# A change to a kernel

A Trainium2 kernel in Tile. Each change is traced through the code before it is run; then its result is given, and at the end why.

## The inputs

From the reference program:

~~~python
D_MODEL = 1024
BATCH = 1
SEQ = 2048
DEPTH = 1
HEAD_DIM = 64
HEADS_PER_GROUP = 8
DILATION_GROUPS = ((128, 1), (512, 4), (2048, 16))
N_GROUPS = len(DILATION_GROUPS)
ATTN_QKV_WIDTH = N_GROUPS * HEADS_PER_GROUP * HEAD_DIM
ATTN_OUT_WIDTH = HEADS_PER_GROUP * HEAD_DIM
BAND_BLOCK = 128
ROPE_THETA = 10000.0
LRU_WIDTH = 1024
LRU_BLOCKS = 16
LRU_BLOCK_WIDTH = LRU_WIDTH // LRU_BLOCKS
CONV_WIDTH = 4
LRU_C = 8.0
N_BRANCHES = 2
SPLIT_SIZES = (ATTN_QKV_WIDTH, ATTN_QKV_WIDTH, ATTN_QKV_WIDTH, ATTN_OUT_WIDTH,
               LRU_WIDTH, LRU_WIDTH, N_BRANCHES * D_MODEL)
IN_WIDTH = sum(SPLIT_SIZES)
SPLIT_POINTS = [int(v) for v in np.cumsum(SPLIT_SIZES)[:-1]]
DEEPNORM_ALPHA = (2.0 * DEPTH) ** 0.25
DEEPNORM_BETA = (8.0 * DEPTH) ** -0.25
LN_EPS = 1e-5
NEG_INF = -1e30
kernel_name = "hybrid_dilated_attn_rglru_deepnorm"
~~~

The reference program's inputs, by name, type and shape:

~~~text
x: float32 [1, 2048, 1024]
w_in: float32 [1, 1024, 9216]
b_in: float32 [1, 9216]
conv_w: float32 [1, 4, 1024]
conv_b: float32 [1, 1024]
lru_wr: float32 [1, 16, 64, 64]
lru_br: float32 [1, 1024]
lru_wi: float32 [1, 16, 64, 64]
lru_bi: float32 [1, 1024]
lru_lambda: float32 [1, 1024]
w_attn_proj: float32 [1, 512, 1024]
w_lru_proj: float32 [1, 1024, 1024]
w_out: float32 [1, 1024, 1024]
b_out: float32 [1, 1024]
ln_gain: float32 [1, 1024]
ln_bias: float32 [1, 1024]
~~~

## The kernel

This version passes the check below.

~~~python
from contextlib import ExitStack
import concourse.bass as bass
import concourse.tile as tile
from concourse import mybir
from concourse.masks import make_identity
from concourse._compat import with_exitstack
F32 = mybir.dt.float32
F32R = mybir.dt.float32r
AF = mybir.ActivationFunctionType
ALU = mybir.AluOpType
PSUM = bass.MemoryType.PSUM
DRAM = bass.MemoryType.DRAM
P = 128
S = 2048
D = 1024
KT = 8
NCH = 4
CH = 512
HP = 4
NEG = 1e30
ALPHA = 2.0 ** 0.25
EPS = 1e-5
FT_Q, FT_K, FT_V = 0, 12, 24
FT_GA, FT_U, FT_GL, FT_MA, FT_MB = 36, 40, 48, 56, 64
@with_exitstack
def hybrid_block_kernel(ctx: ExitStack, tc: tile.TileContext, a: dict, out: bass.AP):
    nc = tc.nc
    sp, act, dve, pool, pe = nc.sync, nc.scalar, nc.vector, nc.gpsimd, nc.tensor
    def flat(t):
        return t.bitcast(F32)
    dram = ctx.enter_context(tc.tile_pool(name="dram", bufs=1, space=DRAM))
    ga_scr = dram.tile([4 * P, S], F32, name="ga_scr")
    o_scr = [dram.tile([S, HP * 132], F32, name=f"o_scr{g}") for g in range(3)]
    at_scr = dram.tile([4 * P, S], F32, name="at_scr")
    hb_scr = dram.tile([D, S], F32, name="hb_scr")
    mg_scr = dram.tile([2 * D, S], F32, name="mg_scr")
    me_scr = dram.tile([D, S], F32, name="me_scr")
    cst = ctx.enter_context(tc.tile_pool(name="cst", bufs=1))
    ident = cst.tile([P, P], F32, name="ident")
    make_identity(nc, ident)
    mask = cst.tile([P, 256], F32, name="mask")
    pool.memset(mask, 0.0)
    pool.affine_select(out=mask[:, 0:P], in_=mask[:, 0:P], pattern=[[1, P]],
                       compare_op=ALU.is_ge, fill=NEG, base=0, channel_multiplier=-1)
    pool.affine_select(out=mask[:, P:256], in_=mask[:, P:256], pattern=[[-1, P]],
                       compare_op=ALU.is_ge, fill=NEG, base=0, channel_multiplier=1)
    b72 = cst.tile([P, 72], F32, name="b72")
    sp.dma_start(b72, a["b_in"])
    bh = cst.tile([P, 72], F32, name="bh")
    dve.tensor_scalar(out=bh, in0=b72, scalar1=0.5, scalar2=None, op0=ALU.mult)
    bq = cst.tile([P, 12], F32, name="bq")
    dve.tensor_scalar(out=bq, in0=b72[:, 0:12], scalar1=-0.125, scalar2=None, op0=ALU.mult)
    lr = cst.tile([P, 8, 8], F32, name="lr")
    sp.dma_start(lr, a["lru_vec"])
    brh = cst.tile([P, 2, 8], F32, name="brh")
    dve.tensor_scalar(out=brh, in0=lr[:, 5:7, :], scalar1=0.5, scalar2=None, op0=ALU.mult)
    sp2 = cst.tile([P, 8], F32, name="sp2")
    def softplus():
        lam = lr[:, 7, :]
        t = [cst.tile([P, 8], F32, name=f"spt{i}") for i in range(4)]
        dve.tensor_scalar(out=t[0], in0=lam, scalar1=-1.0, scalar2=None, op0=ALU.mult)
        dve.tensor_tensor(out=t[1], in0=lam, in1=t[0], op=ALU.min)
        act.activation(t[1], t[1], AF.Exp)
        dve.tensor_scalar(out=t[2], in0=t[1], scalar1=2.0, scalar2=None, op0=ALU.add)
        dve.reciprocal(out=t[2], in_=t[2])
        dve.tensor_tensor(out=t[1], in0=t[1], in1=t[2], op=ALU.mult)
        dve.tensor_tensor(out=t[2], in0=t[1], in1=t[1], op=ALU.mult)
        dve.tensor_scalar(out=t[3], in0=t[2], scalar1=1.0 / 17, scalar2=1.0 / 15, op0=ALU.mult, op1=ALU.add)
        for c in (13, 11, 9, 7, 5, 3, 1):
            dve.tensor_tensor(out=t[3], in0=t[3], in1=t[2], op=ALU.mult)
            dve.tensor_scalar(out=t[3], in0=t[3], scalar1=1.0 / c, scalar2=None, op0=ALU.add)
        dve.tensor_tensor(out=t[3], in0=t[3], in1=t[1], op=ALU.mult)
        dve.tensor_scalar(out=t[0], in0=t[0], scalar1=0.0, scalar2=2.0, op0=ALU.max, op1=ALU.mult)
        dve.scalar_tensor_tensor(out=sp2, in0=t[3], scalar=4.0, in1=t[0], op0=ALU.mult, op1=ALU.add)
    softplus()
    X = ctx.enter_context(tc.tile_pool(name="X", bufs=32))
    w_p = ctx.enter_context(tc.tile_pool(name="w_p", bufs=3))
    rs_p = ctx.enter_context(tc.tile_pool(name="rs_p", bufs=3))
    def big(shape, dt, name):
        return X.tile(shape, dt, name=name, tag="X")
    st12 = ctx.enter_context(ExitStack())
    at_p = st12.enter_context(tc.tile_pool(name="at_p", bufs=1))
    st_ps = ctx.enter_context(ExitStack())
    ps = st_ps.enter_context(tc.tile_pool(name="ps", bufs=2, space=PSUM))
    xh, xl = {}, {}
    def load_x(c, kp):
        h = big([P, 2, CH], F32R, f"xh{c}{kp}")
        l = big([P, 2, CH], F32R, f"xl{c}{kp}")
        j = 4 * c + kp
        r = at_p.tile([P, 2, CH], F32, tag=("q", "k", "cos", "sin")[j % 4], name=f"xr{c}{kp}")
        sp.dma_start(r, a["xT"][:, 2 * kp:2 * kp + 2, c * CH:(c + 1) * CH])
        for k in range(2):
            act.activation(h[:, k], r[:, k], AF.Copy)
            dve.tensor_tensor(out=l[:, k], in0=r[:, k], in1=flat(h[:, k]), op=ALU.subtract)
            xh[c, 2 * kp + k] = h[:, k]
            xl[c, 2 * kp + k] = l[:, k]
    W = {}
    def prep_w(f, half):
        r = w_p.tile([P, 4, P], F32, tag="wr", name=f"wr{f}_{half}")
        sp.dma_start(r, a["w_in"][f, :, 4 * half:4 * half + 4, :])
        h = w_p.tile([P, 4, P], F32R, tag="wh", name=f"wh{f}_{half}")
        l = w_p.tile([P, 4, P], F32R, tag="wl", name=f"wl{f}_{half}")
        act.activation(h, r, AF.Copy)
        pool.tensor_tensor(out=l, in0=r, in1=flat(h), op=ALU.subtract)
        W[f, half] = (h, l)
    order = []
    jobs = {"n": 0}
    late = []
    def defer(lag, fn):
        late.append((jobs["n"] + lag, fn))
    def run_late(final=False):
        while late and (final or late[0][0] <= jobs["n"]):
            late.pop(0)[1]()
    def job(f, c, evac, between=None):
        jobs["n"] += 1
        acc = ps.tile([P, CH], F32, tag="pj", name=f"pj{f}_{c}")
        n = 0
        for half in range(2):
            wh, wl = W[f, half]
            for k in range(4):
                kk = 4 * half + k
                for w, xx in ((wh, xh), (wh, xl), (wl, xh)):
                    pe.matmul(acc, w[:, k, :], xx[c, kk], start=(n == 0), stop=(n == 23))
                    n += 1
                    if n % 8 == 0:
                        if between:
                            between()
                        if n == 8:
                            run_late()
        evac(acc, f, c)
    def rs(name):
        return rs_p.tile([P, CH], F32, tag="rs", name=name)
    def evac_ga(acc, f, c):
        i = f - FT_GA
        t, g = rs(f"gat{i}{c}"), rs(f"gag{i}{c}")
        act.activation(t, acc, AF.Tanh, scale=0.5, bias=bh[:, f:f + 1])
        dve.tensor_scalar(out=g, in0=acc, scalar1=0.5, scalar2=bh[:, f:f + 1], op0=ALU.mult, op1=ALU.add)
        dve.scalar_tensor_tensor(out=g, in0=t, scalar=1.0, in1=g, op0=ALU.add, op1=ALU.mult)
        act.dma_start(ga_scr[i * P:(i + 1) * P, c * CH:(c + 1) * CH], g)
    def evac_mg(acc, f, c):
        i = f - FT_MA
        t = rs(f"mg{i}{c}")
        act.activation(t, acc, AF.Tanh, scale=0.5, bias=bh[:, f:f + 1])
        act.dma_start(mg_scr[i * P:(i + 1) * P, c * CH:(c + 1) * CH], t)
    prep_w(FT_GA, 0)
    load_x(0, 0)
    load_x(0, 1)
    prep_w(FT_GA, 1)
    for j in range(2, 4 * NCH):
        load_x(*divmod(j, 4))
    seq = [FT_GA + i for i in range(4)]
    for hp in range(HP):
        for g in range(3):
            seq += [FT_Q + 4 * g + hp, FT_K + 4 * g + hp, FT_V + 4 * g + hp]
        seq.append(FT_MA + hp)
    for i in range(8):
        seq += [FT_U + i, FT_GL + i]
        seq.append(FT_MA + 4 + i)
    seq += [FT_MB + 4 + i for i in range(4)]
    nxt = {f: (seq[i + 1] if i + 1 < len(seq) else None) for i, f in enumerate(seq)}
    def run_tile(f, evac, between=None):
        for c in range(NCH):
            if c == 2 and nxt[f] is not None:
                prep_w(nxt[f], 0)
            if c == 3 and nxt[f] is not None:
                prep_w(nxt[f], 1)
            job(f, c, evac, between)
    for i in range(4):
        run_tile(FT_GA + i, evac_ga)
    cos = at_p.tile([P, S], F32, tag="cos", name="cos")
    sin = at_p.tile([P, S], F32, tag="sin", name="sin")
    sp.dma_start(cos, a["cos"])
    sp.dma_start(sin, a["sin"])
    qT = at_p.tile([P, S], F32, tag="q", name="qT")
    kT = at_p.tile([P, S], F32, tag="k", name="kT")
    vv = at_p.tile([P, 16, 130], F32, tag="v", name="vv")
    dve.memset(vv[:, :, 0:1], 1.0)
    dve.memset(vv[:, :, 129:130], 1.0)
    cur = {"g": 0}
    tog = {"n": 0}
    def copy_ps(dst, src):
        tog["n"] += 1
        if tog["n"] % 2:
            act.activation(dst, src, AF.Copy)
        else:
            dve.tensor_copy(dst, src)
    def evac_qk(acc, f, c):
        g = cur["g"]
        isq = f < FT_K
        raw, sw = rs(f"raw{f}_{c}"), rs(f"sw{f}_{c}")
        if isq:
            act.activation(raw, acc, AF.Identity, scale=-0.125, bias=bq[:, f:f + 1])
        else:
            act.activation(raw, acc, AF.Identity, bias=b72[:, f:f + 1])
        for b in range(4):
            sp.dma_start(sw[32 * b:32 * b + 32], raw[32 * (b ^ 1):32 * (b ^ 1) + 32])
        cs = slice(c * CH, (c + 1) * CH)
        dve.tensor_tensor(out=raw, in0=raw, in1=cos[:, cs], op=ALU.mult)
        pool.tensor_tensor(out=sw, in0=sw, in1=sin[:, cs], op=ALU.mult)
        dst = (qT if isq else kT)[:, cs]
        dve.tensor_tensor(out=dst, in0=raw, in1=sw, op=ALU.add)
    def evac_v(acc, f, c):
        g = cur["g"]
        vt = rs(f"vt{f}_{c}")
        if g == 2:
            act.activation(vt.rearrange("p (r i) -> p i r", r=16), acc.rearrange("p (i r) -> p i r", r=16),
                           AF.Identity, bias=b72[:, f:f + 1])
        else:
            act.activation(vt, acc, AF.Identity, bias=b72[:, f:f + 1])
        tp = ps.tile([P, 4, P], F32, tag="t", name=f"vtp{f}_{c}", bufs=3)
        for b in range(4):
            if g == 1:
                src = vt.rearrange("p (j r) -> p r j", r=4)[:, b, :]
            else:
                src = vt[:, b * P:(b + 1) * P]
            pe.transpose(tp[:, b, :], src, ident)
        if g < 2:
            copy_ps(vv[:, 4 * c:4 * c + 4, 1:129], tp)
        else:
            for r4 in range(4):
                copy_ps(vv[32 * c:32 * c + 32].rearrange("p (q r) f -> p q r f", r=4)[:, :, r4, 1:129],
                        tp[32 * r4:32 * r4 + 32])
    def attention(hp, g):
        st = {}
        def lhs(t, h, n):
            hs = slice(h * 64, h * 64 + 64)
            if g == 0:
                return t[hs, n * P:(n + 1) * P]
            if g == 1:
                c, r = divmod(n, 4)
                return t[hs, c * CH:(c + 1) * CH].rearrange("p (j r) -> p r j", r=4)[:, r, :]
            return t[hs].rearrange("p (i r) -> p r i", r=16)[:, n, :]
        def prev(n):
            if g == 0:
                return n - 1 if n >= 1 else None
            if g == 1:
                return n - 4 if n >= 4 else None
            return None
        def step_s(n):
            pv = prev(n)
            lo = 0 if pv is not None else P
            s = [ps.tile([P, 256], F32, tag="s", name=f"s{hp}{g}_{n}_{h}", bufs=3) for h in range(2)]
            if n % 2 == 0:
                st["o"] = at_p.tile([P, 2, 132], F32, tag="osb", name=f"osb{hp}{g}_{n}", bufs=2)
            osb = st["o"]
            for h in range(2):
                q = lhs(qT, h, n)
                if pv is None:
                    k = lhs(kT, h, n)
                elif g == 0:
                    k = kT[h * 64:h * 64 + 64, (n - 1) * P:(n + 1) * P]
                else:
                    c, r = divmod(n, 4)
                    k = kT[h * 64:h * 64 + 64, (c - 1) * CH:(c + 1) * CH].rearrange("p (j r) -> p r j", r=4)[:, r, :]
                pe.matmul(s[h][:, lo:256], q, k, start=True, stop=True)
            p = at_p.tile([P, 2, 256], F32, tag="p", name=f"p{hp}{g}_{n}", bufs=3)
            for h in range(2):
                m = osb[:, n % 2, 130 + h:131 + h]
                dve.tensor_tensor_reduce(out=p[:, h, lo:256], in0=s[h][:, lo:256], in1=mask[:, lo:256],
                                         scale=1.0, scalar=3e38, op0=ALU.add, op1=ALU.min, accum_out=m)
                act.activation(p[:, h, lo:256], p[:, h, lo:256], AF.Exp, scale=-1.0, bias=m)
            st["p", n] = (p, lo, osb)
        def step_t(n):
            p, lo, osb = st["p", n]
            pt = ps.tile([P, 4, P], F32, tag="t", name=f"pt{hp}{g}_{n}", bufs=3)
            ptb = at_p.tile([P, 4, P], F32, tag="pt", name=f"ptb{hp}{g}_{n}", bufs=2)
            for h in range(2):
                for x in range(lo // P, 2):
                    pe.transpose(pt[:, 2 * h + x, :], p[:, h, x * P:(x + 1) * P], ident)
            if lo == 0:
                copy_ps(ptb, pt)
            else:
                copy_ps(ptb.rearrange("p (h x) f -> p h x f", x=2)[:, :, 1, :],
                        pt.rearrange("p (h x) f -> p h x f", x=2)[:, :, 1, :])
            st["t", n] = ptb
        def step_v(n):
            p, lo, osb = st.pop(("p", n))
            ptb = st.pop(("t", n))
            o = ps.tile([P, 130], F32, tag="t", name=f"o{hp}{g}_{n}", bufs=3)
            pv = prev(n)
            for h in range(2):
                for x in range(lo // P, 2):
                    kb = n if x else pv
                    pe.matmul(o[:, h * 65:h * 65 + 65], ptb[:, 2 * h + x, :], vv[:, kb, h * 65:h * 65 + 65],
                              start=(x == lo // P), stop=(x == 1))
            copy_ps(osb[:, n % 2, 0:130], o)
            if n % 2:
                dst = o_scr[g][:, hp * 132:(hp + 1) * 132]
                if g == 0:
                    dst = dst[(n - 1) * P:(n + 1) * P].rearrange("(b q) f -> q b f", b=2)
                elif g == 1:
                    c, r = divmod(n - 1, 4)
                    dst = dst[c * CH:(c + 1) * CH].rearrange("(q r) f -> q r f", r=4)[:, r:r + 2]
                else:
                    dst = dst.rearrange("(q r) f -> q r f", r=16)[:, n - 1:n + 1]
                sp.dma_start(dst, osb)
        for n in range(18):
            if n < 16:
                step_s(n)
            if 1 <= n <= 16:
                step_t(n - 1)
            if n >= 2:
                step_v(n - 2)
            yield
    pend = []
    def make_between():
        def between():
            if not pend:
                return
            it = pend[0]
            it[1] += 1
            want = it[2][min(it[1], len(it[2])) - 1]
            while it[3] < want:
                it[3] += 1
                try:
                    next(it[0])
                except StopIteration:
                    pend.pop(0)
                    return
        return between
    between = make_between()
    def drain():
        while pend:
            for _ in pend.pop(0)[0]:
                pass
    for hp in range(HP):
        for g in range(3):
            cur["g"] = g
            run_tile(FT_Q + 4 * g + hp, evac_qk, between)
            drain()
            run_tile(FT_K + 4 * g + hp, evac_qk, between)
            if g == 2:
                run_tile(FT_V + 4 * g + hp, evac_v, between)
                pend.append([attention(hp, g), 0, [min(19, 2 * (i + 1)) for i in range(12)], 0])
                run_tile(FT_MA + hp, evac_mg, between)
            else:
                f = FT_V + 4 * g + hp
                sched = []
                cum = [3, 6, 9, 11, 13, 15, 19]
                last = 0
                for v in cum:
                    for j in range(3):
                        sched.append(last + (v - last) * (j + 1) // 3)
                    last = v
                for c in range(NCH):
                    if c == 2:
                        prep_w(nxt[f], 0)
                    if c == 3:
                        prep_w(nxt[f], 1)
                    job(f, c, evac_v, between)
                    if c == 0:
                        pend.append([attention(hp, g), 0, sched, 0])
    drain()
    def lru_weights(f):
        r = rs_p.tile([P, 2, P], F32, tag="rs", name=f"gwr{f}")
        sp.dma_start(r[:, 0, :], a["wr"][f])
        sp.dma_start(r[:, 1, :], a["wi"][f])
        h = at_p.tile([P, 2, P], F32R, tag="osb", name=f"gwh{f}", bufs=2)
        l = at_p.tile([P, 2, P], F32R, tag="osb", name=f"gwl{f}", bufs=2)
        act.activation(h, r, AF.Copy)
        dve.tensor_tensor(out=l, in0=r, in1=flat(h), op=ALU.subtract)
        return [(h[:, j], l[:, j]) for j in range(2)]
    hst = {}
    def tmp(tag, name, bufs=1, dt=F32):
        return at_p.tile([P, CH], dt, tag=tag, name=name, bufs=bufs)
    def evac_u(acc, f, c):
        i = f - FT_U
        if c == 0:
            hst["ub"] = at_p.tile([P, S + 4], F32, tag="v", name=f"ub{i}")
            dve.memset(hst["ub"][:, 0:3], 0.0)
            hst["gw"] = lru_weights(i)
            hst["h"] = at_p.tile([P, S], F32, tag="q", name=f"h{i}")
        ub, h = hst["ub"], hst["h"]
        act.activation(ub[:, 3 + c * CH:3 + (c + 1) * CH], acc, AF.Identity, bias=b72[:, f:f + 1])
        nm = f"{i}_{c}"
        v = tmp("p", "v" + nm, 3)
        o = c * CH
        dve.tensor_scalar(out=v, in0=ub[:, o:o + CH], scalar1=lr[:, 0, i:i + 1], scalar2=lr[:, 4, i:i + 1],
                          op0=ALU.mult, op1=ALU.add)
        for j in range(1, 4):
            dve.scalar_tensor_tensor(out=v, in0=ub[:, o + j:o + j + CH], scalar=lr[:, j, i:i + 1], in1=v,
                                     op0=ALU.mult, op1=ALU.add)
        vhl = at_p.tile([P, 2, CH], F32R, tag="sin", name="vhl" + nm)
        vh, vl = vhl[:, 0], vhl[:, 1]
        act.activation(vh, v, AF.Copy)
        dve.tensor_tensor(out=vl, in0=v, in1=flat(vh), op=ALU.subtract)
        gw = hst["gw"]
        defer(1, lambda: lru_b(i, c, v, vh, vl, gw, h))
    def lru_b(i, c, v, vh, vl, gw, h):
        nm = f"{i}_{c}"
        o = c * CH
        t = []
        for j in range(2):
            g = ps.tile([P, CH], F32, tag="s", name=f"g{j}{nm}", bufs=3)
            wh, wl = gw[j]
            pe.matmul(g, wh, vh, start=True, stop=False)
            pe.matmul(g, wh, vl, start=False, stop=False)
            pe.matmul(g, wl, vh, start=False, stop=True)
            tt = tmp("pt", f"t{j}{nm}", 2)
            act.activation(tt, g, AF.Tanh, scale=0.5, bias=brh[:, j, i:i + 1])
            t.append(tt)
        tr, ti = t
        dve.scalar_tensor_tensor(out=ti, in0=ti, scalar=1.0, in1=v, op0=ALU.add, op1=ALU.mult)
        act.activation(tr, tr, AF.Tanh, scale=sp2[:, i:i + 1], bias=sp2[:, i:i + 1])
        q = v
        dve.tensor_scalar(out=q, in0=tr, scalar1=1.0, scalar2=None, op0=ALU.add)
        dve.reciprocal(out=q, in_=q)
        act.activation(tr, tr, AF.Sqrt)
        dve.tensor_tensor(out=tr, in0=tr, in1=q, op=ALU.mult)
        dve.tensor_tensor(out=tr, in0=tr, in1=ti, op=ALU.mult)
        dve.tensor_scalar(out=q, in0=q, scalar1=2.0, scalar2=-1.0, op0=ALU.mult, op1=ALU.add)
        dve.tensor_tensor_scan(out=h[:, o:o + CH], data0=q, data1=tr,
                               initial=(0.0 if c == 0 else h[:, o - 1:o]), op0=ALU.mult, op1=ALU.add)
    def evac_gl(acc, f, c):
        i = f - FT_GL
        h = hst["h"]
        o = c * CH
        t, g = rs(f"glt{i}{c}"), rs(f"glg{i}{c}")
        act.activation(t, acc, AF.Tanh, scale=0.5, bias=bh[:, f:f + 1])
        dve.tensor_scalar(out=g, in0=acc, scalar1=0.5, scalar2=bh[:, f:f + 1], op0=ALU.mult, op1=ALU.add)
        dve.scalar_tensor_tensor(out=g, in0=t, scalar=1.0, in1=g, op0=ALU.add, op1=ALU.mult)
        pool.tensor_tensor(out=g, in0=g, in1=h[:, o:o + CH], op=ALU.mult)
        pool.dma_start(hb_scr[i * P:(i + 1) * P, o:o + CH], g)
    def combine(tt):
        rows = slice(tt * P, (tt + 1) * P)
        oc = at_p.tile([P, 3, 4, 132], F32, tag="k", name=f"oc{tt}", bufs=1)
        for g in range(3):
            sp.dma_start(oc[:, g], o_scr[g][rows].rearrange("t (h f) -> t h f", h=4))
        ga = at_p.tile([P, 4, P], F32, tag="cos", name=f"ga{tt}")
        sp.dma_start(ga, ga_scr.rearrange("(h p) t -> p h t", p=P)[:, :, rows])
        mm = oc[:, :, :, 130:132]
        M = at_p.tile([P, 4, 2], F32, tag="cM", name=f"cM{tt}", bufs=1)
        E = at_p.tile([P, 3, 4, 2], F32, tag="cE", name=f"cE{tt}", bufs=1)
        L = at_p.tile([P, 3, 4, 2], F32, tag="cL", name=f"cL{tt}", bufs=1)
        dve.tensor_tensor(out=M, in0=mm[:, 0], in1=mm[:, 1], op=ALU.min)
        dve.tensor_tensor(out=M, in0=M, in1=mm[:, 2], op=ALU.min)
        for g in range(3):
            dve.tensor_tensor(out=E[:, g], in0=M, in1=mm[:, g], op=ALU.subtract)
        act.activation(E, E, AF.Exp)
        for g in range(3):
            dve.tensor_tensor(out=L[:, g, :, 0:1], in0=E[:, g, :, 0:1], in1=oc[:, g, :, 0:1], op=ALU.mult)
            dve.tensor_tensor(out=L[:, g, :, 1:2], in0=E[:, g, :, 1:2], in1=oc[:, g, :, 129:130], op=ALU.mult)
        dve.tensor_tensor(out=M, in0=L[:, 0], in1=L[:, 1], op=ALU.add)
        dve.tensor_tensor(out=M, in0=M, in1=L[:, 2], op=ALU.add)
        dve.reciprocal(out=M, in_=M)
        for g in range(3):
            dve.tensor_tensor(out=E[:, g], in0=E[:, g], in1=M, op=ALU.mult)
            ov = oc[:, g, :, 1:129].rearrange("p h (e d) -> p h e d", e=2)
            pool.tensor_tensor(out=ov, in0=ov, in1=E[:, g].unsqueeze(3).broadcast_to([P, 4, 2, 64]), op=ALU.mult)
        ov = [oc[:, g, :, 1:129] for g in range(3)]
        pool.tensor_tensor(out=ov[0], in0=ov[0], in1=ov[1], op=ALU.add)
        pool.tensor_tensor(out=ov[0], in0=ov[0], in1=ov[2], op=ALU.add)
        def fin():
            tp = ps.tile([P, 4, P], F32, tag="t", name=f"ctp{tt}", bufs=3)
            for h in range(4):
                pe.transpose(tp[:, h, :], oc[:, 0, h, 1:129], ident)
            dve.tensor_tensor(out=ga, in0=ga, in1=tp, op=ALU.mult)
            sp.dma_start(at_scr.rearrange("(h p) t -> p h t", p=P)[:, :, rows], ga)
        defer(3, fin)
    for i in range(8):
        run_tile(FT_U + i, evac_u)
        combine(2 * i)
        run_tile(FT_GL + i, evac_gl)
        combine(2 * i + 1)
        run_tile(FT_MA + 4 + i, evac_mg)
    run_late(True)
    st12.close()
    X2 = ctx.enter_context(tc.tile_pool(name="X2", bufs=12))
    def big2(shape, dt, name):
        return X2.tile(shape, dt, name=name, tag="X2")
    HH = {}
    def load_h(c, k):
        j = 12 * c + k
        t = (big2 if j % 20 < 12 else big)([P, 2, CH], F32R, f"h{c}_{k}")
        r = w_p.tile([P, CH], F32, tag="wr", name=f"hraw{c}_{k}")
        src = at_scr[k * P:(k + 1) * P] if k < 4 else hb_scr[(k - 4) * P:(k - 3) * P]
        sp.dma_start(r, src[:, c * CH:(c + 1) * CH])
        act.activation(t[:, 0], r, AF.Copy)
        dve.tensor_tensor(out=t[:, 1], in0=r, in1=flat(t[:, 0]), op=ALU.subtract)
        HH[c, k] = t
    FW = {}
    def prep_fw(f):
        wa = big([P, 2, 4, P], F32R, f"wa{f}")
        wl = [big([P, 2, 4, P], F32R, f"wl{f}{j}") for j in range(2)]
        for j, w in enumerate([wa] + wl):
            r = rs(f"fwr{f}{j}").rearrange("p (k f) -> p k f", f=P)
            sp.dma_start(r, a["w_f1"][f, :, 4 * j:4 * j + 4, :])
            act.activation(w[:, 0], r, AF.Copy, scale=0.5)
            dve.scalar_tensor_tensor(out=w[:, 1], in0=r, scalar=0.5, in1=flat(w[:, 0]), op0=ALU.mult, op1=ALU.subtract)
            for k in range(4):
                FW[f, 4 * j + k] = (w[:, 0, k, :], w[:, 1, k, :])
    WO = {}
    def prep_wo(k):
        h, l = big([P, D], F32R, f"woh{k}"), big([P, D], F32R, f"wol{k}")
        for j in range(2):
            cs = slice(j * CH, (j + 1) * CH)
            r = rs(f"wor{k}{j}")
            sp.dma_start(r, a["w_out"][k * P:(k + 1) * P, cs])
            act.activation(h[:, cs], r, AF.Copy)
            dve.tensor_tensor(out=l[:, cs], in0=r, in1=flat(h[:, cs]), op=ALU.subtract)
        WO[k] = (h, l)
    for i in range(4):
        run_tile(FT_MB + 4 + i, evac_mg)
        if i < 3:
            for k in range(4 * i, 4 * i + 4):
                load_h(0, k)
    st_ps.close()
    fp = ctx.enter_context(tc.tile_pool(name="fp", bufs=2, space=PSUM))
    for f in range(8):
        prep_fw(f)
    for c in range(NCH):
        cs = slice(c * CH, (c + 1) * CH)
        for f in range(8):
            ga = w_p.tile([P, CH], F32, tag="wh", name=f"gA{c}{f}")
            gb = w_p.tile([P, CH], F32, tag="wl", name=f"gB{c}{f}")
            sp.dma_start(ga, mg_scr[f * P:(f + 1) * P, cs])
            sp.dma_start(gb, mg_scr[D + f * P:D + (f + 1) * P, cs])
            ya = fp.tile([P, CH], F32, tag="ya", name=f"ya{c}{f}")
            yb = fp.tile([P, CH], F32, tag="yb", name=f"yb{c}{f}")
            for k in range(12):
                y = ya if k < 4 else yb
                wh, wl = FW[f, k]
                xx = HH[c, k]
                pe.matmul(y, wh, xx[:, 0], start=(k in (0, 4)), stop=False)
                pe.matmul(y, wh, xx[:, 1], start=False, stop=False)
                pe.matmul(y, wl, xx[:, 0], start=False, stop=(k in (3, 11)))
            dve.scalar_tensor_tensor(out=ga, in0=ga, scalar=1.0, in1=ya, op0=ALU.add, op1=ALU.mult)
            dve.scalar_tensor_tensor(out=gb, in0=gb, scalar=1.0, in1=yb, op0=ALU.add, op1=ALU.mult)
            pool.tensor_tensor(out=ga, in0=ga, in1=gb, op=ALU.add)
            pool.dma_start(me_scr[f * P:(f + 1) * P, cs], ga)
            if c + 1 < NCH:
                for k in range(12 * f // 8, 12 * (f + 1) // 8):
                    load_h(c + 1, k)
            else:
                prep_wo(f)
    vec = []
    for j in range(3):
        t = big2([P, D], F32, f"vec{j}")
        sp.dma_start(t, a["vecs"][j:j + 1, :].broadcast_to([P, D]))
        vec.append(t)
    epst = cst.tile([P, 1], F32, name="epst")
    dve.memset(epst, EPS)
    for tt in range(16):
        rows = slice(tt * P, (tt + 1) * P)
        m = big2([P, 8, P], F32, f"m{tt}")
        sp.dma_start(m, me_scr.rearrange("(k p) t -> p k t", p=P)[:, :, rows])
        mh = big2([P, 8, P], F32R, f"mh{tt}")
        ml = big2([P, 8, P], F32R, f"ml{tt}")
        act.activation(mh, m, AF.Copy)
        pool.tensor_tensor(out=ml, in0=m, in1=flat(mh), op=ALU.subtract)
        x = big([P, D], F32, f"x{tt}")
        sp.dma_start(x, a["x"][rows, :])
        dve.scalar_tensor_tensor(out=x, in0=x, scalar=ALPHA, in1=vec[0], op0=ALU.mult, op1=ALU.add)
        st = cst.tile([P, 2, 6], F32, tag="st", name=f"st{tt}", bufs=2)
        for hf in range(2):
            hs = slice(hf * CH, (hf + 1) * CH)
            z = fp.tile([P, CH], F32, tag="z", name=f"z{tt}{hf}", bufs=4)
            for k in range(8):
                wh, wl = WO[k][0][:, hs], WO[k][1][:, hs]
                pe.matmul(z, mh[:, k], wh, start=(k == 0), stop=False)
                pe.matmul(z, mh[:, k], wl, start=False, stop=False)
                pe.matmul(z, ml[:, k], wh, start=False, stop=(k == 7))
            dve.tensor_tensor(out=x[:, hs], in0=x[:, hs], in1=z, op=ALU.add)
            dve.bn_stats(out=st[:, hf, :], in_=x[:, hs])
        mv = cst.tile([P, 4], F32, tag="mv", name=f"mv{tt}", bufs=2)
        dve.bn_aggr(out=mv[:, 0:2], in_=st)
        act.activation(mv[:, 2:3], mv[:, 1:2], AF.Sqrt, bias=epst)
        dve.reciprocal(out=mv[:, 2:3], in_=mv[:, 2:3])
        dve.tensor_scalar(out=mv[:, 1:2], in0=mv[:, 1:2], scalar1=EPS, scalar2=-0.5, op0=ALU.add, op1=ALU.mult)
        dve.tensor_tensor(out=mv[:, 3:4], in0=mv[:, 2:3], in1=mv[:, 2:3], op=ALU.mult)
        dve.tensor_scalar(out=mv[:, 3:4], in0=mv[:, 3:4], scalar1=mv[:, 1:2], scalar2=1.5, op0=ALU.mult, op1=ALU.add)
        dve.tensor_tensor(out=mv[:, 2:3], in0=mv[:, 2:3], in1=mv[:, 3:4], op=ALU.mult)
        for hf in range(2):
            hs = slice(hf * CH, (hf + 1) * CH)
            dve.scalar_tensor_tensor(out=x[:, hs], in0=x[:, hs], scalar=mv[:, 0:1], in1=vec[1][:, hs],
                                     op0=ALU.subtract, op1=ALU.mult)
            dve.scalar_tensor_tensor(out=x[:, hs], in0=x[:, hs], scalar=mv[:, 2:3], in1=vec[2][:, hs],
                                     op0=ALU.mult, op1=ALU.add)
            act.dma_start(out[rows, hs], x[:, hs])
def _layout(inp):
    import numpy as np
    i = {k: np.asarray(v) for k, v in inp.items()}
    half = 32
    inv = np.float32(10000.0) ** (-np.arange(half, dtype=np.float32) / np.float32(half))
    ang = (np.arange(S, dtype=np.float32)[None, :] * inv[:, None]).astype(np.float32)
    co = np.cos(ang.astype(np.float64)).astype(np.float32)
    si = np.sin(ang.astype(np.float64)).astype(np.float32)
    def ft(v):
        return v.reshape(8, P).T
    def blockdiag(w):
        z = np.zeros((8, P, P), w.dtype)
        for g in range(16):
            f, e = divmod(g, 2)
            z[f, 64 * e:64 * e + 64, 64 * e:64 * e + 64] = w[g]
        return z
    d = {
        "x": i["x"].reshape(S, D),
        "xT": i["x"].reshape(S, KT, P).transpose(2, 1, 0),
        "w_in": i["w_in"].reshape(KT, P, 72, P).transpose(2, 1, 0, 3),
        "b_in": i["b_in"].reshape(72, P).T,
        "lru_vec": np.stack([ft(i["conv_w"][0, j]) for j in range(4)]
                            + [ft(i["conv_b"][0]), ft(i["lru_br"][0]), ft(i["lru_bi"][0]), ft(i["lru_lambda"][0])], axis=1),
        "wr": blockdiag(i["lru_wr"][0]),
        "wi": blockdiag(i["lru_wi"][0]),
        "w_f1": np.concatenate([i["w_attn_proj"][0].reshape(4, P, 8, P), i["w_lru_proj"][0].reshape(8, P, 8, P)]
                               ).transpose(2, 1, 0, 3),
        "w_out": i["w_out"][0],
        "vecs": np.stack([i["b_out"][0], i["ln_gain"][0], i["ln_bias"][0]]),
        "cos": np.concatenate([co, co, co, co]),
        "sin": np.concatenate([-si, si, -si, si]),
    }
    return {k: np.ascontiguousarray(v) for k, v in d.items()}
def kernel(**inputs):
    import concourse.bacc as _bacc
    import concourse.tile as _tile
    from concourse import mybir as _mybir
    from concourse.bass_utils import run_bass_kernel_spmd as _run
    nc = _bacc.Bacc("TRN2", target_bir_lowering=False, num_devices=1)
    lay = _layout(inputs)
    arrays, aps = {}, {}
    for name, v in lay.items():
        arrays[f"in_{name}_dram"] = v
        aps[name] = nc.dram_tensor(f"in_{name}_dram", v.shape, _mybir.dt.from_np(v.dtype), kind="ExternalInput").ap()
    out = nc.dram_tensor("out_0_dram", (S, D), _mybir.dt.float32, kind="ExternalOutput").ap()
    with _tile.TileContext(nc) as tc:
        hybrid_block_kernel(tc, aps, out)
    r = _run(nc, [arrays], core_ids=[0])
    return r.results[0]["out_0_dram"].reshape(1, S, D)
~~~

## The check

Each version is built for the chip and then run in the instruction-level simulator with its race detector on. The run must end, and the outputs must be finite and agree with the reference within bounds. A version can fail by a data race, a semaphore race, a deadlock, NaN or inf, wrong values, a read of memory that it has not written, or a refusal by the build. The simulator fills memory that was never written with NaN and refuses most reads of bytes that still belong to an earlier tile. Tile gives a tile its slot at its first write; tiles of one tag take their slots in the order in which the code first writes them, while other ready work may be reordered; a deadlock over slots is found when the kernel is built.

## Change 1, to the kernel above

~~~diff
--- before.py
+++ after.py
@@ -73,6 +73,8 @@
         dve.tensor_scalar(out=t[0], in0=t[0], scalar1=0.0, scalar2=2.0, op0=ALU.max, op1=ALU.mult)
         dve.scalar_tensor_tensor(out=sp2, in0=t[3], scalar=4.0, in1=t[0], op0=ALU.mult, op1=ALU.add)
     softplus()
+    sp4n = cst.tile([P, 8], F32, name="sp4n")
+    dve.tensor_scalar(out=sp4n, in0=sp2, scalar1=-2.0, scalar2=None, op0=ALU.mult)
     X = ctx.enter_context(tc.tile_pool(name="X", bufs=32))
     w_p = ctx.enter_context(tc.tile_pool(name="w_p", bufs=3))
     rs_p = ctx.enter_context(tc.tile_pool(name="rs_p", bufs=3))
@@ -109,8 +111,9 @@
     def defer(lag, fn):
         late.append((jobs["n"] + lag, fn))
     def run_late(final=False):
-        while late and (final or late[0][0] <= jobs["n"]):
-            late.pop(0)[1]()
+        for e in [e for e in late if final or e[0] <= jobs["n"]]:
+            late.remove(e)
+            e[1]()
     def job(f, c, evac, between=None):
         jobs["n"] += 1
         acc = ps.tile([P, CH], F32, tag="pj", name=f"pj{f}_{c}")
@@ -128,8 +131,6 @@
                         if n == 8:
                             run_late()
         evac(acc, f, c)
-    def rs(name):
-        return rs_p.tile([P, CH], F32, tag="rs", name=name)
     def evac_ga(acc, f, c):
         i = f - FT_GA
         t, g = rs(f"gat{i}{c}"), rs(f"gag{i}{c}")
@@ -158,8 +159,24 @@
         seq.append(FT_MA + 4 + i)
     seq += [FT_MB + 4 + i for i in range(4)]
     nxt = {f: (seq[i + 1] if i + 1 < len(seq) else None) for i, f in enumerate(seq)}
+    def rs(name):
+        return rs_p.tile([P, CH], F32, tag="rs", name=name)
+    FW = {}
+    def prep_fw(f):
+        wa = big([P, 2, 4, P], F32R, f"wa{f}")
+        wl = [big([P, 2, 4, P], F32R, f"wl{f}{j}") for j in range(2)]
+        for j, w in enumerate([wa] + wl):
+            r = rs(f"fwr{f}{j}").rearrange("p (k f) -> p k f", f=P)
+            sp.dma_start(r, a["w_f1"][f, :, 4 * j:4 * j + 4, :])
+            act.activation(w[:, 0], r, AF.Copy, scale=0.5)
+            dve.scalar_tensor_tensor(out=w[:, 1], in0=r, scalar=0.5, in1=flat(w[:, 0]), op0=ALU.mult, op1=ALU.subtract)
+            for k in range(4):
+                FW[f, 4 * j + k] = (w[:, 0, k, :], w[:, 1, k, :])
     def run_tile(f, evac, between=None):
         for c in range(NCH):
+            if c == 1 and nxt[f] is None:
+                for j in range(2):
+                    prep_fw(j)
             if c == 2 and nxt[f] is not None:
                 prep_w(nxt[f], 0)
             if c == 3 and nxt[f] is not None:
@@ -338,6 +355,8 @@
                 sched = []
                 cum = [3, 6, 9, 11, 13, 15, 19]
                 last = 0
+                if g == 0:
+                    sched += [0, 0]
                 for v in cum:
                     for j in range(3):
                         sched.append(last + (v - last) * (j + 1) // 3)
@@ -385,8 +404,9 @@
         act.activation(vh, v, AF.Copy)
         dve.tensor_tensor(out=vl, in0=v, in1=flat(vh), op=ALU.subtract)
         gw = hst["gw"]
-        defer(1, lambda: lru_b(i, c, v, vh, vl, gw, h))
-    def lru_b(i, c, v, vh, vl, gw, h):
+        defer(1, lambda: lru_b(i, c, v, vhl, gw, h))
+    def lru_b(i, c, v, vhl, gw, h):
+        vh, vl = vhl[:, 0], vhl[:, 1]
         nm = f"{i}_{c}"
         o = c * CH
         t = []
@@ -401,14 +421,17 @@
             t.append(tt)
         tr, ti = t
         dve.scalar_tensor_tensor(out=ti, in0=ti, scalar=1.0, in1=v, op0=ALU.add, op1=ALU.mult)
+        q = v
+        act.activation(q, tr, AF.Exp, scale=sp4n[:, i:i + 1], bias=sp4n[:, i:i + 1])
         act.activation(tr, tr, AF.Tanh, scale=sp2[:, i:i + 1], bias=sp2[:, i:i + 1])
-        q = v
-        dve.tensor_scalar(out=q, in0=tr, scalar1=1.0, scalar2=None, op0=ALU.add)
-        dve.reciprocal(out=q, in_=q)
+        w = rs("w" + nm)
+        dve.tensor_scalar(out=q, in0=q, scalar1=0.5, scalar2=0.5, op0=ALU.mult, op1=ALU.add)
+        dve.scalar_tensor_tensor(out=w, in0=tr, scalar=1.0, in1=q, op0=ALU.add, op1=ALU.mult)
+        dve.scalar_tensor_tensor(out=q, in0=w, scalar=2.0, in1=q, op0=ALU.subtract, op1=ALU.mult)
         act.activation(tr, tr, AF.Sqrt)
-        dve.tensor_tensor(out=tr, in0=tr, in1=q, op=ALU.mult)
-        dve.tensor_tensor(out=tr, in0=tr, in1=ti, op=ALU.mult)
-        dve.tensor_scalar(out=q, in0=q, scalar1=2.0, scalar2=-1.0, op0=ALU.mult, op1=ALU.add)
+        dve.tensor_tensor(out=ti, in0=ti, in1=q, op=ALU.mult)
+        dve.scalar_tensor_tensor(out=tr, in0=ti, scalar=-1.0, in1=tr, op0=ALU.mult, op1=ALU.mult)
+        dve.tensor_scalar(out=q, in0=q, scalar1=-2.0, scalar2=-1.0, op0=ALU.mult, op1=ALU.add)
         dve.tensor_tensor_scan(out=h[:, o:o + CH], data0=q, data1=tr,
                                initial=(0.0 if c == 0 else h[:, o - 1:o]), op0=ALU.mult, op1=ALU.add)
     def evac_gl(acc, f, c):
@@ -419,7 +442,7 @@
         act.activation(t, acc, AF.Tanh, scale=0.5, bias=bh[:, f:f + 1])
         dve.tensor_scalar(out=g, in0=acc, scalar1=0.5, scalar2=bh[:, f:f + 1], op0=ALU.mult, op1=ALU.add)
         dve.scalar_tensor_tensor(out=g, in0=t, scalar=1.0, in1=g, op0=ALU.add, op1=ALU.mult)
-        pool.tensor_tensor(out=g, in0=g, in1=h[:, o:o + CH], op=ALU.mult)
+        dve.tensor_tensor(out=g, in0=g, in1=h[:, o:o + CH], op=ALU.mult)
         pool.dma_start(hb_scr[i * P:(i + 1) * P, o:o + CH], g)
     def combine(tt):
         rows = slice(tt * P, (tt + 1) * P)
@@ -456,12 +479,12 @@
                 pe.transpose(tp[:, h, :], oc[:, 0, h, 1:129], ident)
             dve.tensor_tensor(out=ga, in0=ga, in1=tp, op=ALU.mult)
             sp.dma_start(at_scr.rearrange("(h p) t -> p h t", p=P)[:, :, rows], ga)
-        defer(3, fin)
+        defer(4, fin)
     for i in range(8):
+        defer(3, lambda i=i: combine(2 * i))
+        defer(9, lambda i=i: combine(2 * i + 1))
         run_tile(FT_U + i, evac_u)
-        combine(2 * i)
         run_tile(FT_GL + i, evac_gl)
-        combine(2 * i + 1)
         run_tile(FT_MA + 4 + i, evac_mg)
     run_late(True)
     st12.close()
@@ -478,17 +501,6 @@
         act.activation(t[:, 0], r, AF.Copy)
         dve.tensor_tensor(out=t[:, 1], in0=r, in1=flat(t[:, 0]), op=ALU.subtract)
         HH[c, k] = t
-    FW = {}
-    def prep_fw(f):
-        wa = big([P, 2, 4, P], F32R, f"wa{f}")
-        wl = [big([P, 2, 4, P], F32R, f"wl{f}{j}") for j in range(2)]
-        for j, w in enumerate([wa] + wl):
-            r = rs(f"fwr{f}{j}").rearrange("p (k f) -> p k f", f=P)
-            sp.dma_start(r, a["w_f1"][f, :, 4 * j:4 * j + 4, :])
-            act.activation(w[:, 0], r, AF.Copy, scale=0.5)
-            dve.scalar_tensor_tensor(out=w[:, 1], in0=r, scalar=0.5, in1=flat(w[:, 0]), op0=ALU.mult, op1=ALU.subtract)
-            for k in range(4):
-                FW[f, 4 * j + k] = (w[:, 0, k, :], w[:, 1, k, :])
     WO = {}
     def prep_wo(k):
         h, l = big([P, D], F32R, f"woh{k}"), big([P, D], F32R, f"wol{k}")
@@ -506,7 +518,7 @@
                 load_h(0, k)
     st_ps.close()
     fp = ctx.enter_context(tc.tile_pool(name="fp", bufs=2, space=PSUM))
-    for f in range(8):
+    for f in range(2, 8):
         prep_fw(f)
     for c in range(NCH):
         cs = slice(c * CH, (c + 1) * CH)
~~~

### Trace

1. Diff in order.
 - `sp4n`: new [P,8] constant in `cst`, equal to -2·`sp2`.
 - `run_late`: pops by due count from a snapshot instead of from the list head.
 - `rs` is moved lower and keeps tag "rs", 3 slots.
 - `FW`/`prep_fw` are moved up. `run_tile` calls `prep_fw(0)` and `prep_fw(1)` at c == 1 of the last tile, and the later loop becomes `range(2, 8)`.
 - `sched` gains two leading zeros for g == 0.
 - `lru_b` takes `vhl`. It has an added Exp, a new "rs" tile `w` and a Newton step in place of the reciprocal.
 - `evac_gl`: the product moves from Pool to DVE.
 - `fin` lag goes from 3 to 4, and both `combine` calls become deferred, by 3 and by 9.

2. `sp4n` space. In bytes per partition:
 - X is 32·4096 = 131072, `w_p` 9·2048 = 18432, `rs_p` 6144.
 - `at_p`: q, k, cos and sin 32768; v 8320; osb 2112; p 6144; pt 4096; cM/cE/cL 224. Sum 53664.
 - `cst` padded to 32: 512+1024+288+288+64+256+64+32+128+32, then st 128, mv 64, epst 32. Sum 2912.
 - Total 212224. The Trainium skill (SBUF) gives 224 KiB less 16 KiB of scratch, 212992. That leaves 768 bytes, and the growth is 32. `sp2` is written by `softplus()` just before `sp4n` reads it.

3. Is `rs` or `prep_fw` called before its definition? `evac_ga` only names `rs`. Its first call comes from `run_tile(FT_GA + i, evac_ga)`, below the new `def rs`. `load_x` and `prep_w` do not use it. `big` and `flat` exist earlier.

4. Does the early `prep_fw` have slots? X holds 32 tiles: 16 calls of `load_x` times two. `nxt[f] is None` only for f = 71. At c == 1 of that tile, job (71, 0) is already written, and it is the last reader of the c = 0 chunk: 4 `xh` and 4 `xl` tiles, 8 slots. Two `prep_fw` calls need 6. The new writes wait for matmuls that are all earlier in the code. `load_h(0, k)` has j = k < 12 and so uses X2, taking no X slot. Tag order in X stays wa0, wl00, wl01, and so on. The final count is 24 weight tiles plus 8 `h` tiles, 32. The staging tiles `fwr` are each consumed inside their loop trip, so three "rs" slots rotate before `evac_mg` asks for one. `FW[0..1, *]` and `FW[2..7, *]` are all filled before the final loop.

5. Does the slower `sched` let `qT` be overwritten before attention reads it? Each job calls `between` three times. After the append at c == 0 of V there are 9 calls in V and 12 in the next Q. The list is now two zeros, then 1,2,3,4,5,6,7,8,9,9,10,11,11,12,13,13,14,15,16,17,19.
 - Call 12, before `evac_qk` c = 0 writes blocks 0..3: 9 steps, so `step_s(0..8)` are done.
 - Call 15: entry 11, `step_s(0..10)` done, blocks 4..7 overwritten.
 - Call 18: entry 13, `step_s(0..12)` done, blocks 8..11 overwritten.
 - Call 21: entry 16, `step_s(0..15)` done, blocks 12..15 overwritten. This is exact, with no slack.
 The remaining transposes and products read `p`, `ptb` and `vv`, and `drain()` emits them before the K tile. The leading zeros give `it[3] < 0`, false, so nothing runs. V data is written in time: steps lag, so `step_v(n)` reads blocks that `evac_v` of earlier chunks has written (call 9 gives 7 steps, `step_v(4)`, chunk 1).

6. `run_late` with deferred combines. Let n0 be the count before tile U of trip i; there are 12 jobs per trip.
 - n0+2: `lru_b` c = 0.
 - n0+3: `combine(2i)`, then `lru_b` c = 1. `combine` appends `fin` due at n0+7, outside the snapshot.
 - n0+4, n0+5: `lru_b` c = 2, 3. The last runs in GL c = 0 at n == 8, before `evac_gl` reads `h`.
 - n0+7: `fin(2i)`. n0+9: `combine(2i+1)`. Its `fin` is due at n0+13, the next trip's first job.
 - Next `combine` is at n0+15.
 Single-slot tags "k" and "cos" are thus always released by an earlier-written `fin` before the next `oc` and `ga` are written. `vhl` in "sin" is read by `lru_b` at the next job's eighth matmul, before the next `evac_u` writes it.

7. Can the snapshot lose a `fin` under `run_late(True)`? In trip 7, `combine(15)` runs at n0+9, and n0+12 is the last job, so `late` holds just `fin(15)`, due n0+13. The final call runs it, and it defers nothing. It comes before `st12.close()`, and `load_h` reads `at_scr` afterwards. `i=i` binds the trip index.

8. First trip: `kT`, `cos`, `qT` and `sin` have their last readers before the `drain()` that precedes the LRU loop. `o_scr` and `ga_scr` are fully written by then, and Tile orders the DRAM reads. `combine` emitted inside an open accumulation touches no PSUM. `fin` writes tag "t", a bank of its own; "pj" 2, "t" 3 and "s" 3 make 8 banks.

9. LRU algebra. Let u = sp2·(1+tr).
 - Exp with scale and bias `sp4n` gives a = exp(-2u), read from `tr` before Tanh overwrites it. T = tanh(u).
 - (a+1)/2 = 1/(1+T) is the start value. `w` = (T+1)q; (w-2)q is minus the refined reciprocal.
 - `ti*q`, then times -1 and sqrt(T), restores the positive product.
 - `-2q - 1` with negative q gives 2/(1+T) - 1 = a.
 All three match the old values. The skill's ScalarE page measures Exp error at up to 165 ULP; one Newton step squares that relative error. u ≥ 0 keeps Sqrt in domain.

10. Hazards in that block. `q = v` is now written by ACT after DVE's `ti` read `v`; Tile puts in that cross-engine wait. `act.activation(tr, tr, AF.Sqrt)` follows DVE's read for `w`, tracked the same way. The [P,1] scale and bias operands are legal for ACTIVATE. `w` lives entirely inside `lru_b`, so the three "rs" slots cannot be held crosswise by `evac_gl` (t, g) or `lru_weights`. `gw` in "osb" is last read at n0+5 and rewritten after n0+13.

11. `evac_gl` on DVE: all SBUF fp32 operands start at partition 0. The following `pool.dma_start` waits for `g` through Tile.

12. Weighing. No fault was found. The riskiest access is the next group's Q write to `qT` blocks 12..15 under the delayed schedule; entry 16 at call 21 closes it, since `step_s(15)` is emitted just before. The snapshot in `run_late` comes next, closed by `fin(15)` already being in `late`. What remains is the thin SBUF margin. The forecast is that the version should pass.

Verdict before the run: it passes the check (chance of passing: 92 in 100).

### Result

The version passed the check.

## Why change 1 passed

A near version was refused by the build:

~~~text
ValueError: Not enough space for pool "at_p" with 54.40625 kb per partition, max_allocated=0 in MemoryType.SB. There was 53 kb per partition left
  Pool allocated at kernel.py:84
  line 638, in kernel: hybrid_block_kernel(tc, aps, out)
~~~

From that version to this one:

~~~diff
--- before.py
+++ after.py
@@ -425,5 +425,5 @@
         act.activation(q, tr, AF.Exp, scale=sp4n[:, i:i + 1], bias=sp4n[:, i:i + 1])
         act.activation(tr, tr, AF.Tanh, scale=sp2[:, i:i + 1], bias=sp2[:, i:i + 1])
-        w = at_p.tile([P, CH], F32, tag="cos", name="w" + nm)
+        w = rs("w" + nm)
         dve.tensor_scalar(out=q, in0=q, scalar1=0.5, scalar2=0.5, op0=ALU.mult, op1=ALU.add)
         dve.scalar_tensor_tensor(out=w, in0=tr, scalar=1.0, in1=q, op0=ALU.add, op1=ALU.mult)
@@ -450,5 +450,5 @@
         for g in range(3):
             sp.dma_start(oc[:, g], o_scr[g][rows].rearrange("t (h f) -> t h f", h=4))
-        ga = at_p.tile([P, 4, P], F32, tag="ga", name=f"ga{tt}")
+        ga = at_p.tile([P, 4, P], F32, tag="cos", name=f"ga{tt}")
         sp.dma_start(ga, ga_scr.rearrange("(h p) t -> p h t", p=P)[:, :, rows])
         mm = oc[:, :, :, 130:132]
@@ -482,6 +482,6 @@
         defer(4, fin)
     for i in range(8):
-        defer(3, lambda: combine(2 * i))
-        defer(9, lambda: combine(2 * i + 1))
+        defer(3, lambda i=i: combine(2 * i))
+        defer(9, lambda i=i: combine(2 * i + 1))
         run_tile(FT_U + i, evac_u)
         run_tile(FT_GL + i, evac_gl)
~~~

The tightest place is SBUF while `at_p` is open. Its tags sum to 32768 (q, k, cos, sin) + 8320 (v) + 2112 (osb) + 6144 (p) + 4096 (pt) + 224 (cM, cE, cL) = 53664 bytes, or 52.40625 KiB. The message gives 53 kb left, so the pool fits by about 0.6 KiB.

The near version wrote `tag="ga"` for the [P, 4, P] F32 tile. That is one more 2048-byte slot: 53664 + 2048 = 55712 bytes, exactly the 54.40625 kb refused. In the passing version, `ga = at_p.tile([P, 4, P], F32, tag="cos", ...)` reuses the slot of the dead `cos` table and adds nothing.

The scratch tile is then better kept out of "cos". `ga` is written at job n0+3 and held until `fin` at n0+7, while `lru_b` runs at n0+3 to n0+5. A `w` in that single slot would be written in the code before the `fin` that releases it, and would have to wait for that release (not run). `w = rs("w" + nm)` keeps it out: it takes one of three existing slots and dies inside `lru_b`.

The deciding rule comes from the message and the code: each tag adds its own `bufs` slots of its largest tile, and a pool must fit in what remains.

On a chip. No chip run of this version is shown, and a pass in the simulator leaves that open.

The trace in hindsight. The forecast was right. Step 2 decided it: its `at_p` sum of 53664 bytes is the refused size less the 2048-byte `ga` slot. Step 2's "That leaves 768 bytes" rests on a `cst` total of 2912; the message's 53 kb, if unrounded, leaves 608, and the printed lines do not explain the other 160. The result settles the fit either way.

Step 5's schedule recounts correctly: entry 16 at call 21, before `qT` blocks 12..15 are overwritten. Step 6 recounts too: `fin` at n0+7 and n0+13, combines at n0+3, n0+9 and n0+15. Step 10 closed `w` by its short life but did not weigh the choice of "rs" against the "cos" slot that `ga` holds. The pass settles slot order and values for this input.

To carry over. When a change adds a scratch tile to a kernel with under 1 KiB of SBUF to spare, add up the pool in bytes by tag. If a tile shares a single-slot tag instead, check that no deferred piece writes that tag between another tile's first write and its last read.
